# A change to a kernel

A Trainium2 kernel in raw Bass. Each change is traced through the code before it is run; then its result is given, and at the end why.

## The inputs

From the reference program:

~~~python
D_MODEL = 1024
BATCH = 1
SEQ = 1024
DEPTH = 1
DEC_BATCH = 8
DEC_SEQ = 16
PAST_LEN = 512
CHUNK = 64
HEAD_DIM = 64
A_HEADS = 8
A_KV_HEADS = 2
A_GROUP = A_HEADS // A_KV_HEADS
WINDOW = 128
WINDOW_CHUNKS = WINDOW // CHUNK
B_HEADS = 4
B_VDIM = 2 * HEAD_DIM
N_MEM = 256
X_HEADS = 4
X_HEAD_DIM = D_MODEL // X_HEADS
D_FF = 4 * D_MODEL
ROPE_THETA = 10000.0
EPS = 1e-6
Q_BLOCK = 128
A_Q = A_HEADS * HEAD_DIM
A_KV = A_KV_HEADS * HEAD_DIM
B_QK = B_HEADS * 2 * HEAD_DIM
B_V = B_HEADS * B_VDIM
D_IN = A_Q + 2 * A_KV + 2 * B_QK + B_V
D_MIX = A_Q + B_V
kernel_name = "hybrid_swa_sink_diffattn_stream_step"
_drawn_inputs = setup_inputs
def setup_inputs(seed: int = 0) -> dict:
    key = jax.random.key(seed)
    ks = jax.random.split(key, 32)
    f32 = jnp.float32
    nrm = lambda k, shape, scale: jax.random.normal(k, shape, f32) * scale
    gain = lambda k, shape: 1.0 + 0.02 * jax.random.normal(k, shape, f32)
    return {
        "x_prompt": nrm(ks[0], (BATCH, SEQ, D_MODEL), 1.0),
        "x_sample": nrm(ks[1], (DEC_BATCH, DEC_SEQ, D_MODEL), 1.0),
        "cache_swa_k": nrm(ks[2], (DEPTH, DEC_BATCH, WINDOW, A_KV_HEADS, HEAD_DIM), 1.0),
        "cache_swa_v": nrm(ks[3], (DEPTH, DEC_BATCH, WINDOW, A_KV_HEADS, HEAD_DIM), 1.0),
        "cache_diff_k": nrm(ks[4], (DEPTH, DEC_BATCH, PAST_LEN, B_HEADS, 2, HEAD_DIM), 1.0),
        "cache_diff_v": nrm(ks[5], (DEPTH, DEC_BATCH, PAST_LEN, B_HEADS, B_VDIM), 1.0),
        "cache_mem_k": nrm(ks[6], (DEPTH, DEC_BATCH, N_MEM, X_HEADS, X_HEAD_DIM), 1.0),
        "cache_mem_v": nrm(ks[7], (DEPTH, DEC_BATCH, N_MEM, X_HEADS, X_HEAD_DIM), 1.0),
        "mem_prompt": nrm(ks[8], (BATCH, N_MEM, D_MODEL), 1.0),
        "g_attn": gain(ks[9], (DEPTH, D_MODEL)),
        "w_in": nrm(ks[10], (DEPTH, D_MODEL, D_IN), D_MODEL ** -0.5),
        "a_sinks": nrm(ks[11], (DEPTH, A_HEADS), 1.0),
        "lam_q1": nrm(ks[12], (DEPTH, HEAD_DIM), 0.1),
        "lam_k1": nrm(ks[13], (DEPTH, HEAD_DIM), 0.1),
        "lam_q2": nrm(ks[14], (DEPTH, HEAD_DIM), 0.1),
        "lam_k2": nrm(ks[15], (DEPTH, HEAD_DIM), 0.1),
        "g_subln": gain(ks[16], (DEPTH, B_VDIM)),
        "w_out": nrm(ks[17], (DEPTH, D_MIX, D_MODEL), D_MIX ** -0.5),
        "g_mem": gain(ks[18], (DEPTH, D_MODEL)),
        "w_xkv": nrm(ks[19], (DEPTH, D_MODEL, 2 * D_MODEL), D_MODEL ** -0.5),
        "g_cross": gain(ks[20], (DEPTH, D_MODEL)),
        "w_xq": nrm(ks[21], (DEPTH, D_MODEL, D_MODEL), D_MODEL ** -0.5),
        "w_xo": nrm(ks[22], (DEPTH, D_MODEL, D_MODEL), D_MODEL ** -0.5),
        "g_mlp": gain(ks[23], (DEPTH, D_MODEL)),
        "w_up": nrm(ks[24], (DEPTH, D_MODEL, D_FF), D_MODEL ** -0.5),
        "w_down": nrm(ks[25], (DEPTH, D_FF, D_MODEL), D_FF ** -0.5),
        "g_final": gain(ks[26], (D_MODEL,)),
    }
def setup_inputs(seed=0):
    import zlib
    import numpy as np
    out = dict(_drawn_inputs(seed))
    spreads = {}
    factors = {'g_attn': 2.848,
     'a_sinks': 8.0,
     'lam_q2': 8.0,
     'g_subln': 5.172,
     'g_mem': 2.902,
     'g_cross': 8.0,
     'g_mlp': 3.461,
     'g_final': 2.788}
    for name, (base, spread) in spreads.items():
        noise = np.random.default_rng([zlib.crc32(name.encode()), seed]).standard_normal(out[name].shape)
        drawn = base * np.exp(spread * noise) if base else spread * noise
        out[name] = __import__('jax').numpy.asarray(drawn.astype(out[name].dtype))
    for name, factor in factors.items():
        out[name] = (out[name] * factor).astype(out[name].dtype)
    return out
~~~

## The kernel

This version passes the check below. Parts that the changes do not touch are left out, as marked.

~~~python
from contextlib import ExitStack
import concourse.bass as bass
from concourse import mybir
F32 = mybir.dt.float32
F32R = mybir.dt.float32r
ALU = mybir.AluOpType
ACT = mybir.ActivationFunctionType
AX = mybir.AxisListType
P = 128
D = 1024
KD = D // P
SEQ, DECB, DECS = 1024, 8, 16
PT = SEQ // P
TT = PT + 1
# ... lines 15 to 17 left out
NMEM = 256
MT = NMEM // P
UC = 256
UE = KD * UC
DFF = 4 * D
# ... lines 23 to 27 left out
LAM_INIT = 0.2
PAST = 512
SWA = [("swa", t, kv) for t in range(PT) for kv in range(2)]
SWAS = [("swas", b, 0) for b in range(DECB)]
DIFF = [("diff", hd, t) for hd in range(4) for t in range(PT)]
# ... lines 33 to 45 stand in the diff
    for n in counts:
        out.append(out[-1] + n)
    return out
def turn_groups(step):
    kind, x, t = step
# ... lines 51 to 55 left out
H_AT = running(HALVES[s[0]] for s in STEPS)
G_AT = running(turn_groups(s) for s in STEPS)
PREP = {i: [] for i in range(-2, I_END)}
for _t in range(TT):
    PREP[-1].append((("q_swa", _t), _t % 4))
for _g in range(3):
    PREP[-1].append((("k_swa", _g), (TT + _g) % 4))
for _g in range(2):
    PREP[0].append((("kc_swa", _g), 7))
for _b in range(DECB):
    for _g in range(4):
        if _b == 0:
            PREP[I_DIFFS - 5 + _g].append((("kc_diff", _g), 7))
        else:
            PREP[I_DIFFS + _b - 1].append((("kc_diff", 4 * _b + _g), (2, 3, 7)[_g % 3]))
PREP[I_DIFFS - 1] += [(("q8", 0), 7), (("k8", 0), 7)]
for _h in range(4):
    for _g in range(4):
        PREP[I_DIFF - 1 if _h == 0 else I_DIFF + 8 * _h - 5 + _g].append(
            (("head", 4 * _h + _g), (2, 3, 7)[_g % 3] if _h == 0 else 7))
for _g in range(2):
# ... lines 77 to 83 stand in the diff
def prep_before_on_bank(n):
    return max((m for m in range(n) if PREP_LIST[m][2] == PREP_LIST[n][2]), default=None)
def build(nc, a, o):
    ctx = ExitStack()
    with ctx:
        def dram(name, shape):
            return nc.dram_tensor(name, shape, F32).ap()
        def sb(name, shape, dt=F32):
            return ctx.enter_context(nc.sbuf_tensor(name, shape, dt))
        def region(*sets):
            out = []
            for n, tensors in enumerate(sets):
                guards = [nc.sbuf_tensor(*t) for t in tensors]
                if n < len(sets) - 1:
                    out.append([g.__enter__() for g in guards])
                    for g in reversed(guards):
                        g.__exit__(None, None, None)
                else:
                    out.append([ctx.enter_context(g) for g in guards])
            return out
        def sem(name):
            return ctx.enter_context(nc.semaphore(name))
        q_swa_d = dram("q_swa_d", [TOK, 512])
        q_diff_d = dram("q_diff_d", [TOK, 512])
        kv_swa_d = dram("kv_swa_d", [TOK, 256])
        mix_d = dram("mix_d", [TOK, D])
# ... lines 110 to 117 stand in the diff
        sumsq = sb("sumsq", [P, 40])
        rstd = sb("rstd", [P, 40])
        mhalf = sb("mhalf", [P, 4])
        pick = sb("pick", [P, 64])
        pick_c = sb("pick_c", [P, 2, 64])
        side = sb("side", [P, 2])
        lam_in = sb("lam_in", [P, 4, HD])
        lam_p = sb("lam_p", [P, 2, HD])
        lam_s = sb("lam_s", [P, 2])
        lam_e = sb("lam_e", [P, 2])
        neg_lam = sb("neg_lam", [P, 1])
        lam_row = sb("lam_row", [P, 1])
        sink = sb("sink", [P, 8])
        sink_row = sb("sink_row", [P, 1])
        neg_sink = sb("neg_sink", [P, 8])
        neg_sink_row = sb("neg_sink_row", [P, 1])
        subln = sb("subln", [P, P])
        negmax = sb("negmax", [P, 4, 4])
        den = sb("den", [P, 4, 4])
        esink = sb("esink", [P, 4, 4])
        rden = sb("rden", [P, 4, 4])
        ratio = sb("ratio", [P, 4, 1])
        osum = sb("osum", [P, 4, 4])
        ovar = sb("ovar", [P, 4, 4])
        orstd = sb("orstd", [P, 4, 4])
        osum8 = sb("osum8", [P, 4])
        ovar8 = sb("ovar8", [P, 4])
        orstd8 = sb("orstd8", [P, 4])
        oscale = sb("oscale", [P, 4])
        junk = sb("junk", [P, P])
        (q_raw,), (ostage,), (qx_stage,), (p_x, pt_x, zx), (sq, hid_hi, hid_lo) = region(
# ... lines 149 to 155 left out
        (x_in, rope_tab, rope_a, rope_b, stage), (v_x, kt_x, v_x2), (h,) = region(
# ... lines 157 to 159 left out
            [("h", [P, TT, D], F32)])
        (xt_hi, xt_lo), = region(
            [("xt_hi", [P, KD, TOK], F32R), ("xt_lo", [P, KD, TOK], F32R)])
# ... lines 163 to 175 left out
        zd = part(2304, DECB, 4, P)
# ... lines 177 to 185 left out
        zs = part(Y + 8192, DECB, P)
        kc_swa = part(Y + 9216, DECB, P)
        vc_swa = part(Y + 10240, DECB, P)
        ktc_swa = part(Y + 11264, DECB, P)
        vn_swa = part(Y + 12288, DECB, P)
        head_q, head_k, head_v = ([part(Y + 8192 * p + 1024 * n, PT, P) for p in range(2)] for n in range(3))
        qt_head = [part(Y + 4096 + 2048 * p, 1024) for p in range(2)]
        kt_head = [part(Y + 5120 + 2048 * p, 1024) for p in range(2)]
# ... lines 194 to 201 stand in the diff
        s_ident = sem("s_ident")
        s_const = sem("s_const")
        s_mhalf = sem("s_mhalf")
        s_lam = sem("s_lam")
        s_lame = sem("s_lame")
        s_raw = [sem("s_raw0"), sem("s_raw1")]
        s_whi = sem("s_whi")
        s_wlo = sem("s_wlo")
# ... lines 210 to 218 left out
        s_xt = sem("s_xt")
        s_gemm = sem("s_gemm")
        s_evac = sem("s_evac")
        s_rope = sem("s_rope")
        s_store = [sem(f"s_store{i}") for i in range(4)]
# ... lines 224 to 237 stand in the diff
        s_prep = sem("s_prep")
        s_prepev = sem("s_prepev")
        s_sc = sem("s_sc")
        s_mask = sem("s_mask")
        s_rowmax = sem("s_rowmax")
# ... lines 243 to 248 left out
        s_av = sem("s_av")
# ... lines 250 to 272 left out
        U_KV, U_IN, U_OUT, U_XQ, U_XO, U_MLP = 0, 8, 17, 21, 25, 29
# ... lines 274 to 276 left out
        Q_KV, Q_IN, Q_OUT, Q_XQ, Q_XO = 0, 16, 97, 133, 157
# ... lines 278 to 301 left out
        mem_k, mem_v = (o[n].rearrange("l b n h d -> (l b n) (h d)") for n in ("mem_k_prompt", "mem_v_prompt"))
# ... lines 303 to 338 left out
        for q in [*range(Q_OUT), *range(Q_XQ, Q_XO)]:
            store_count[q % 4] += 16 * len(stores(q))
            store_goal[q] = store_count[q % 4]
            if q == Q_OUT - 1:
                stored_in = list(store_count)
# ... lines 344 to 386 left out
        def _(sp):
            def load_unit(u):
                if u >= 2:
                    sp.wait_ge(s_wlo, u - 1)
                sp.dma_start(w_raw[:, u % 2, :].rearrange("p (k n) -> p k n", k=KD), units[u])\
                    .then_inc(s_raw[u % 2], 16)
            def load_tile(f, src):
                if f >= 4:
                    sp.wait_ge(s_xs, f - 3)
                sp.dma_start(x_in[:, f % 4, :], src).then_inc(s_x[f % 4], 16)
            def load_gain(name):
                g = a[name] if name == "g_final" else a[name][0]
                sp.dma_start(gain[:, :], g.partition_broadcast(P)).then_inc(s_gain, 16)
# ... lines 400 to 403 left out
            for t in range(MT):
                load_tile(F_MEM + t, a["mem_prompt"][0, t * P:(t + 1) * P, :])
            load_unit(0)
            load_unit(1)
# ... lines 408 to 410 left out
            for n, name in enumerate(("lam_q1", "lam_k1", "lam_q2", "lam_k2")):
# ... lines 412 to 417 left out
            for u in range(2, U_IN + 1):
                load_unit(u)
            sp.wait_ge(s_xs, MT)
            load_gain("g_attn")
            load_unit(U_IN + 1)
            for t in range(2, TT):
                load_tile(F_N1 + t, x_tile(t))
            for u in range(U_IN + 2, U_IN + 7):
                load_unit(u)
            for q in range(Q_IN + 3 * TT - 4, Q_IN + 3 * TT):
                sp.wait_ge(s_store[q % 4], store_goal[q])
# ... lines 429 to 435 stand in the diff
            sp.dma_start(kc_swa, a["cache_swa_k"].rearrange("l b s h d -> s (l b) (h d)")).then_inc(s_swa_in, 16)
            sp.dma_start(vc_swa, a["cache_swa_v"].rearrange("l b s h d -> s (l b) (h d)")).then_inc(s_swa_in, 16)
            sp.dma_start(vn_swa[0:DECS], kv_swa_d[SEQ:TOK, P:2 * P].rearrange("(b q) n -> q b n", q=DECS))\
                .then_inc(s_swa_in, 16)
            def load_stream_keys(b):
                if b >= 2:
                    sp.wait_ge(s_prep, PREP_NO[("kc_diff", 4 * (b - 2) + 3)] + 1)
                sp.dma_start(kc_diff[b % 2], a["cache_diff_k"][0, b].rearrange("(t p) h c d -> p t (h c d)", p=P))\
                    .then_inc(s_kd[b % 2], 16)
            def load_stream_values(b):
                sp.wait_ge(s_av, I_DIFFS if b < 2 else I_DIFFS + b - 1)
# ... lines 447 to 449 left out
            def load_head(hd, parts):
                cs = slice(hd * P, (hd + 1) * P)
                for n in parts:
                    dst, src = ((head_q, q_diff_d[0:SEQ, cs]), (head_k, dk_p[:, cs]), (head_v, dv_p[:, cs]))[n]
                    sp.dma_start(dst[hd % 2], src.rearrange("(t p) n -> p t n", p=P)).then_inc(s_head_in[hd % 2], 16)
            load_stream_keys(0)
            load_stream_keys(1)
            for i in range(4):
# ... lines 458 to 465 stand in the diff
            for b in range(2, DECB - 2):
                load_stream_keys(b + 1)
                load_stream_values(b)
            load_stream_keys(DECB - 1)
            sp.wait_ge(s_prep, PREP_NO[("kc_diff", 4 * 6 + 3)] + 1)
            load_head(0, (0, 1))
            sp.wait_ge(s_prep, PREP_NO[("kc_diff", 4 * 7 + 3)] + 1)
            load_head(0, (2,))
            load_stream_values(DECB - 2)
            load_stream_values(DECB - 1)
            sp.wait_ge(s_av, I_DIFF)
            load_head(1, (0, 1, 2))
            sp.wait_ge(s_out, I_DIFF)
            for t in range(PT - 1):
                sp.dma_start(h[:, t, :], x_tile(t)).then_inc(s_h, 16)
            for hd in range(2, 4):
                sp.wait_ge(s_av, I_DIFF + 8 * (hd - 1))
# ... lines 483 to 495 left out
            sp.wait_ge(s_av, I_X)
            sp.wait_ge(s_out, I_X)
            for t in range(PT - 1, TT):
                sp.dma_start(h[:, t, :], x_tile(t)).then_inc(s_h, 16)
            for t in range(2, TT):
                load_mix(t)
# ... lines 502 to 552 stand in the diff
            w_up, w_down = a["w_up"][0], a["w_down"][0]
            up_rows = w_up.rearrange("(k p) n -> p k n", p=P)
            down_rows = w_down.rearrange("(k p) n -> p k n", p=P)
            def load_up(g):
                sp.wait_ge(s_wlo, g * 2 + (U_MLP - 1))
                sp.dma_start(w_raw[:, 1, :].rearrange("p (k n) -> p k n", k=KD),
                             up_rows[:, :, bass.ds(g * UC, UC)]).then_inc(s_raw[1], 16)
            def load_down(g):
                sp.wait_ge(s_wlo, g * 2 + U_MLP)
# ... lines 562 to 577 left out
        def _(pool):
            pool.memset(mhalf[:, :], -0.5).then_inc(s_mhalf, 1)
            pool.wait_ge(s_mhalf, 1)
            for dst, src in ((sk_s, "cache_swa_k"), (sv_s, "cache_swa_v")):
                old = a[src].rearrange("l b s h d -> (l b) s (h d)")
                pool.dma_start(dst[:, 0:P - DECS, :], old[:, DECS:P, :]).then_inc(s_cache, 16)
            def rsqrt(f):
                n = norm_no(f)
                pool.wait_ge(s_sq, n + 1)
                pool.tensor_scalar(rstd[:, n:n + 1], sumsq[:, n:n + 1], 1.0 / D, EPS, ALU.mult, ALU.add).then_inc(s_var, 1)
                pool.wait_ge(s_var, n + 1)
                pool.tensor_tensor(rstd[:, n:n + 1], rstd[:, n:n + 1], mhalf[:, 0:1], ALU.pow).then_inc(s_rstd, 1)
            def store(q):
                pool.wait_ge(s_evac, q + 1)
                src = stage if q < Q_XQ else qx_stage
                for dst, part in stores(q):
# ... lines 594 to 596 left out
                    pool.dma_start(dst, staged).then_inc(s_store[q % 4], 16)
# ... lines 598 to 609 left out
            pool.wait_ge(s_gemm, Q_OUT)
# ... lines 611 to 629 left out
            for i in range(I_X + 3):
                if i == I_SWAS + 1:
                    pool.wait_ge(s_sc, H_AT[I_SWAS])
# ... lines 633 to 654 left out
            for i in range(4):
                pool.wait_ge(s_store[i], store_count[i])
        @block.scalar
        def _(act):
            def copy(out, in_, **kw):
                return nc.scalar.activation(out, in_, ACT.Copy, **kw)
            def split_hi(u):
                act.wait_ge(s_raw[u % 2], 16 * (u // 2 + 1))
                if u >= 3:
                    act.wait_ge(s_gemm, last_step(u - 3) + 1)
                copy(w_hi[:, wslot(u), :], w_raw[:, u % 2, :]).then_inc(s_whi, 1)
# ... lines 666 to 688 left out
            for t in range(TT):
                if t + 1 < TT:
                    square(F_N1 + t + 1)
                if t == 0:
                    act.wait_ge(s_gemm, Q_IN)
# ... lines 694 to 700 left out
            def prep_out(n):
                what, k = PREP_LIST[n][1]
                src = ps[PREP_LIST[n][2]]
                blocks = src.rearrange("p (k t) -> p k t", k=4)
                act.wait_ge(s_prep, n + 1)
                if what == "q_swa" and k < PT:
                    last = copy(qt_swa[:, :, k * P:(k + 1) * P], blocks, scale=HD ** -0.5)
                elif what == "q_swa":
                    act.wait_ge(s_zero, 1)
                    for hd in range(8):
                        rows = slice(64 * (hd // 4), 64 * (hd // 4) + 64)
                        last = copy(zs[rows, :, 16 * hd:16 * hd + 16],
                                    blocks[rows, hd % 4, :].rearrange("p (b q) -> p b q", q=DECS), scale=HD ** -0.5)
                elif what == "k_swa":
                    w = min(4, TT - 4 * k) * P
                    last = copy(kt_swa[:, 512 * k:512 * k + w], src[:, 0:w])
                elif what == "kc_swa":
                    last = copy(ktc_swa[:, 4 * k:4 * k + 4, :], blocks)
                elif what == "head":
                    hd, g = divmod(k, 4)
                    dst = (qt_head if g < 2 else kt_head)[hd % 2]
                    last = copy(dst[:, 512 * (g % 2):512 * (g % 2) + 512], src, scale=HD ** -0.5 if g < 2 else 1.0)
                elif what == "q8":
                    act.wait_ge(s_zero, 2)
                    for hd in range(4):
                        for c in range(2):
                            rows = slice(64 * c, 64 * c + 64)
                            at = 32 * hd + 16 * c
                            last = copy(zd[rows, :, hd, at:at + 16],
                                        blocks[rows, hd, :].rearrange("p (b q) -> p b q", q=DECS), scale=HD ** -0.5)
                elif what == "k8":
                    last = copy(kt8, blocks)
                elif what == "mix8":
                    last = copy(mix8[:, 512 * k:512 * k + 512], src)
                elif what == "kc_diff":
                    b, kb = divmod(k, 4)
                    last = copy(ktc_diff[b % 2][:, :, kb * P:(kb + 1) * P], blocks)
# ... lines 738 to 744 stand in the diff
                dst = turned[:, i % 2, :] if i < I_X else pt_x[:, i % 2, :]
                if i >= 2:
                    act.wait_ge(s_av, i - 1)
                for g in range(turn_groups(STEPS[i])):
                    n = G_AT[i] + g
                    src = ps[4 + n % 2]
                    act.wait_ge(s_pt, n + 1)
                    if kind == "swas":
                        copy(dst[:, 0:P], src[:, 0:P])
                        last = copy(dst[0:DECS, P:2 * P], src[0:DECS, P:2 * P])
                    elif kind == "diffs":
                        copy(dst[:, 0:256], src[:, 0:256])
                        last = copy(dst[0:DECS, 256:320], src[0:DECS, 256:320])
                    else:
# ... lines 759 to 763 left out
                        last = copy(dst[:, 512 * g:512 * g + w], src[:, 0:w])
                    last.then_inc(s_at, 1)
            def exps(i):
                kind, x, y = STEPS[i]
                if i >= 2:
                    act.wait_ge(s_pt, G_AT[i - 1])
                for j in range(HALVES[kind]):
                    s, p = score_parts(i, j), prob_parts(i, j)
                    act.wait_ge(s_negmax, H_AT[i] + j + 1)
# ... lines 773 to 781 left out
            def out_act(i):
                kind, x, y = STEPS[i]
                if kind == "diff":
                    act.wait_ge(s_av, i + 1)
                    nc.scalar.activation(junk[:, :], out_bank(i)[:, 0:P], ACT.Square, scale=rden[:, i % 4, 0:1],
                                         accum_out=osum[:, i % 4, 0:1]).then_inc(s_osq, 1)
                if kind == "cross":
                    act.wait_ge(s_av, i + 1)
                    copy(xt_hi[:, 4 * y:4 * y + 4, x * P:(x + 1) * P],
                         out_bank(i).rearrange("p (k t) -> p k t", k=4)).then_inc(s_ohi, 1)
                if kind == "crosss":
                    act.wait_ge(s_av, i + 1)
                    copy(xt_hi[:, :, SEQ + 32 * x:SEQ + 32 * x + 32],
                         out_bank(i)[:, 0:256].rearrange("p (k t) -> p k t", k=KD)).then_inc(s_ohi, 1)
            def attention(before, first, end):
                for what, _ in PREP[before]:
                    prep_out(PREP_NO[what])
                for i in range(first, end + 3):
                    if i == I_DIFF + 8:
                        act.wait_ge(s_prepev, PREP_NO[("mix8", 1)] + 1)
                        for hd in range(4):
                            last = nc.scalar.activation(gain[:, hd * P:(hd + 1) * P], mix8[:, 512 + hd * P:512 + (hd + 1) * P],
                                                        ACT.Square, accum_out=osum8[:, hd:hd + 1])
                        last.then_inc(s_mix8q, 1)
                    if first <= i - 3 < end:
                        out_act(i - 3)
                    if first <= i - 2 < end:
                        turned_out(i - 2)
                    if i < end:
                        for what, _ in PREP[i]:
# ... lines 812 to 817 stand in the diff
                    act.wait_ge(s_out, I_X)
                turned_hi(F_MIX + t, t * P)
                if t == 4:
                    split_hi(U_OUT + 2)
            split_hi(U_OUT + 3)
            split_hi(U_XQ)
# ... lines 824 to 829 left out
            for u in range(U_XQ + 1, U_XO + 2):
                split_hi(u)
            act.wait_ge(s_gemm, Q_XO)
            attention(*PHASES[1])
            for u in range(U_XO + 2, U_MLP):
                split_hi(u)
            def split_up_hi(g, s, used):
                act.wait_ge(s_raw[1], g * 16 + 16 * ((U_MLP + 1) // 2))
                act.wait_ge(*used)
                copy(w_hi[:, s, :], w_raw[:, 1, :]).then_inc(s_whi, 1)
            def split_down_hi(g, used):
                act.wait_ge(s_raw[0], g * 16 + 16 * ((U_MLP + 1) // 2 + 1))
                act.wait_ge(*used)
                copy(w_hi[:, 2, :], w_raw[:, 0, :]).then_inc(s_whi, 1)
# ... lines 844 to 886 left out
        def _(dve):
# ... lines 888 to 893 left out
            def split_lo(u):
                dve.wait_ge(s_whi, u + 1)
                V.tensor_tensor(w_lo[:, wslot(u), :], w_raw[:, u % 2, :], w_hi[:, wslot(u), :].bitcast(F32),
                                ALU.subtract).then_inc(s_wlo, 1)
# ... lines 898 to 912 left out
            def finish_projection(q):
                bank = ps[q % 4]
                dve.wait_ge(s_gemm, q + 1)
                if q >= 4:
                    dve.wait_ge(s_store[q % 4], store_goal[q - 4])
# ... lines 918 to 936 left out
            def add_residual(q, first):
                c, t = divmod(q - first, TT)
                dst = h[:, t, c * UC:(c + 1) * UC]
                dve.wait_ge(s_gemm, q + 1)
                V.tensor_tensor(dst, dst, ps[q % 4][:, 0:UC], ALU.add).then_inc(s_evac, 1)
            def stage_cross_queries(q):
                dve.wait_ge(s_gemm, q + 1)
                if q >= Q_XQ + 4:
                    dve.wait_ge(s_store[q % 4], store_goal[q - 4])
# ... lines 946 to 982 left out
            def row_max(i):
                kind, x, y = STEPS[i]
                for j in range(HALVES[kind]):
                    s = score_parts(i, j)
                    dve.wait_ge(s_sc, H_AT[i] + j + 1)
# ... lines 988 to 1032 left out
            def out_dve(i):
                kind, x, y = STEPS[i]
                bank = out_bank(i)
                if kind in ("swa", "swas", "diffs"):
                    dve.wait_ge(s_av, i + 1)
# ... lines 1038 to 1047 left out
                elif kind == "swas":
                    for kv in range(2):
                        for par in range(2):
                            src = bank[64 * kv:64 * kv + 64, 0:P].rearrange("p (j r q) -> p j r q", r=2, q=DECS)
                            last = V.tensor_copy(
                                mix_t[64 * par:64 * par + 64, 2 * kv:2 * kv + 2, x * DECS:(x + 1) * DECS],
                                src[:, 2 * kv:2 * kv + 2, par, :])
# ... lines 1055 to 1057 left out
                else:
                    dve.wait_ge(s_ohi, i - I_X + 1)
                    if kind == "cross":
                        src = bank.rearrange("p (k t) -> p k t", k=4)
                        where = (slice(None), slice(4 * y, 4 * y + 4), slice(x * P, (x + 1) * P))
                    else:
                        src = bank[:, 0:256].rearrange("p (k t) -> p k t", k=KD)
                        where = (slice(None), slice(0, KD), slice(SEQ + 32 * x, SEQ + 32 * x + 32))
                    last = V.tensor_tensor(xt_lo[where], src, xt_hi[where].bitcast(F32), ALU.subtract)
                last.then_inc(s_out, 1)
            def attention(before, first, end):
                for i in range(first, end + 3):
                    if i == I_DIFF + 10:
                        dve.wait_ge(s_mix8r, 1)
                        for hd in range(4):
                            part8 = mix8[:, 512 + hd * P:512 + (hd + 1) * P]
# ... lines 1074 to 1082 stand in the diff
                    if first <= i - 3 < end:
                        out_dve(i - 3)
                    if first <= i - 1 < end:
                        combine(i - 1)
                    if i < end:
                        row_max(i)
            attention(*PHASES[0])
            dve.wait_ge(s_h, 16 * TT)
            for t in range(TT):
# ... lines 1092 to 1094 left out
                if t == 4:
                    split_lo(U_OUT + 2)
            for q in range(Q_OUT + TT - 1, Q_XQ):
                add_residual(q, Q_OUT)
                c, t = divmod(q - Q_OUT, TT)
                if t == 0 and 1 <= c < 3:
                    split_lo(U_OUT + c + 2)
# ... lines 1102 to 1109 left out
            for q in range(Q_XQ + 4, Q_XO):
                c, r = divmod(q - Q_XQ, 6)
                if r == (4 if c == 0 else 1):
                    split_lo(U_XQ + 1 + c)
                stage_cross_queries(q)
            split_lo(U_XO + 1)
# ... lines 1116 to 1125 stand in the diff
                dve.wait_ge(s_whi, no)
                V.tensor_tensor(w_lo[:, s, :], w_raw[:, raw, :], w_hi[:, s, :].bitcast(F32), ALU.subtract)\
                    .then_inc(s_wlo, 1)
            def hidden(ci, parity):
                for b in range(GF):
# ... lines 1131 to 1182 left out
        def _(pe):
            mm = nc.tensor.matmul
# ... lines 1185 to 1199 left out
            def project(q, u, tok):
# ... lines 1201 to 1207 left out
                last.then_inc(s_gemm, 1)
            def project_all(first_q, first_u, count, feed):
                if feed is not None:
                    turn(feed)
                for c in range(count):
                    pe.wait_ge(s_wlo, first_u + c + 1)
# ... lines 1214 to 1228 left out
            for c in range(8):
                pe.wait_ge(s_wlo, U_KV + c + 1)
                if c == 0:
                    pe.wait_ge(s_xt, 2 * MT)
# ... lines 1233 to 1235 left out
            def prep(n):
                _, (what, k), b = PREP_LIST[n]
# ... lines 1238 to 1241 left out
                if what == "q_swa":
                    blocks = [q_raw[:, k, P * g:P * (g + 1)] for g in range(4)]
                elif what == "k_swa":
                    count = min(4, TT - 4 * k)
                    blocks = [kv_all[:, 4 * k + g, 0:P] for g in range(count)]
                elif what == "kc_swa":
                    pe.wait_ge(s_swa_in, 48)
                    blocks = [kc_swa[:, 4 * k + g, :] for g in range(4)]
                elif what == "head":
                    hd, g = divmod(k, 4)
# ... lines 1252 to 1254 left out
                    blocks = [raw[:, 4 * (g % 2) + x, :] for x in range(4)]
                elif what in ("q8", "k8"):
                    pe.wait_ge(s_q8, 32)
                    raw = q8 if what == "q8" else k8
                    blocks = [raw[:, P * x:P * (x + 1)] for x in range(4)]
                elif what == "mix8":
                    pe.wait_ge(s_out, I_DIFF)
                    blocks = [mix_t[:, 4 * k + x, :] for x in range(4)]
                elif what == "kc_diff":
                    b_, kb = divmod(k, 4)
                    if k == 4:
                        pe.wait_ge(s_exp, H_AT[I_DIFFS])
                    if kb == 0:
                        pe.wait_ge(s_kd[b_ % 2], 16 * (b_ // 2 + 1))
                    blocks = [kc_diff[b_ % 2][:, kb, P * x:P * (x + 1)] for x in range(4)]
# ... lines 1270 to 1277 stand in the diff
            def scores(i):
                kind, x, y = STEPS[i]
                back = 1 if kind == "diffs" or (kind == "diff" and (y >= 4 or y == 0)) else 2
                if i >= back and i not in (I_X, I_X + 1):
                    pe.wait_ge(s_exp, H_AT[i - back + 1])
                if i == 0:
                    pe.wait_ge(s_prepev, PREP_NO[("k_swa", 2)] + 1)
                if i == I_SWAS:
                    pe.wait_ge(s_prepev, PREP_NO[("kc_swa", 1)] + 1)
                if kind == "diff" and y == 0:
                    pe.wait_ge(s_prepev, PREP_NO[("head", 4 * x + 3)] + 1)
                if kind == "diffs":
                    pe.wait_ge(s_prepev, PREP_NO[("kc_diff", 4 * x + 3) if x else ("k8", 0)] + 1)
# ... lines 1291 to 1297 stand in the diff
                for j in range(HALVES[kind]):
                    s = score_parts(i, j)
                    if kind == "swa":
                        rows = slice(64 * y, 64 * y + 64)
                        first = max(x - 1, 0)
                        for g in range(2):
                            last = mm(s[:, g, P * (first - x + 1):NMEM], qt_swa[rows, 2 * j + g, x * P:(x + 1) * P],
                                      kt_swa[rows, first * P:(x + 1) * P], start=True, stop=True)
                    elif kind == "swas":
                        mm(s[:, 0, 0:P], zs[:, x, :], ktc_swa[:, x, :], start=True, stop=True)
                        last = mm(s[:, 0, P:P + DECS], zs[:, x, :],
                                  kt_swa[:, SEQ + x * DECS:SEQ + (x + 1) * DECS], start=True, stop=True)
                    elif kind == "diff":
                        rows = slice(64 * j, 64 * j + 64)
                        n = (y + 1) * P
                        for k0 in range(0, n, 512):
                            k1 = min(n, k0 + 512)
                            last = mm(s[:, 0, k0:k1], qt_head[x % 2][rows, y * P:(y + 1) * P],
                                      kt_head[x % 2][rows, k0:k1], start=True, stop=True)
                    elif kind == "diffs":
                        for hd in range(4):
                            mm(s[:, 0, 0:PAST], zd[:, x, hd, :], ktc_diff[x % 2][:, hd, :],
                               start=(hd == 0), stop=(hd == 3))
                        for hd in range(4):
                            last = mm(s[:, 0, PAST:PAST + DECS], zd[:, x, hd, :],
                                      kt8[:, hd, x * DECS:(x + 1) * DECS], start=(hd == 0), stop=(hd == 3))
                    elif kind == "cross":
# ... lines 1325 to 1331 stand in the diff
                            b = 2 * x + r
# ... lines 1333 to 1339 stand in the diff
                kind, x, y = STEPS[i]
                pe.wait_ge(s_comb, i + 1)
                p = probs[:, i % 2, :] if i < I_X else p_x[:, i % 2, :]
                if kind == "swa":
                    blocks = [2 * k + 1 for k in range(4)] if x == 0 else list(range(8))
                else:
                    blocks = list(range({"diff": y + 1, "cross": 4, "crosss": 2}.get(kind, 0)))
                for g in range(turn_groups(STEPS[i])):
# ... lines 1348 to 1354 left out
                    elif kind == "diffs":
                        for kb in range(4):
                            mm(b[:, 64 * kb:64 * kb + 64], p[:, kb * P:(kb + 1) * P], pick_c[:, i % 2, :],
                               start=True, stop=True)
                        last = mm(b[0:DECS, 256:320], p[:, PAST:PAST + DECS], pick_c[:, i % 2, :],
                                  start=True, stop=True)
                    else:
                        for k, blk in enumerate(blocks[4 * g:4 * g + 4]):
                            last = tr(b[:, k * P:(k + 1) * P], p[:, blk * P:(blk + 1) * P], ident[:, :])
                    last.then_inc(s_pt, 1)
            def values(i):
                kind, x, y = STEPS[i]
                pe.wait_ge(s_at, G_AT[i + 1])
                if i < I_X:
# ... lines 1369 to 1373 left out
                pt = turned[:, i % 2, :] if i < I_X else pt_x[:, i % 2, :]
                if kind == "swa":
                    kbs = [1] if x == 0 else [0, 1]
                    for g in range(4):
                        for kb in kbs:
                            blk = g if x == 0 else 2 * g + kb
                            last = mm(out[:, 64 * g:64 * g + 64], pt[:, blk * P:(blk + 1) * P],
                                      kv_all[:, x - 1 + kb, P + 64 * y:P + 64 * y + 64],
                                      start=(kb == kbs[0]), stop=(kb == 1))
                elif kind == "swas":
                    mm(out[:, 0:P], vc_swa[:, x, :], pt[:, 0:P], start=True, stop=False)
                    last = mm(out[:, 0:P], vn_swa[0:DECS, x, :], pt[0:DECS, P:2 * P], start=False, stop=True)
                elif kind == "diff":
                    for kb in range(y + 1):
                        last = mm(out[:, 0:P], pt[:, kb * P:(kb + 1) * P], head_v[x % 2][:, kb, :],
                                  start=(kb == 0), stop=(kb == y))
                elif kind == "diffs":
                    pe.wait_ge(s_vd[x % 2], 32 * (x // 2 + 1))
                    for hd in range(4):
                        cs = slice(hd * P, (hd + 1) * P)
                        for kb in range(4):
                            mm(out[:, 16 * hd:16 * hd + 16], vc_diff[x % 2][:, kb, cs],
                               pt[:, 64 * kb + 16 * hd:64 * kb + 16 * hd + 16], start=(kb == 0), stop=False)
                        last = mm(out[:, 16 * hd:16 * hd + 16], vn_diff[x % 2][0:DECS, cs],
# ... lines 1398 to 1404 stand in the diff
                            for kb in range(MT):
                                last = mm(out[:, k * P:(k + 1) * P],
                                          v_mem(0, kb)[:, (4 * y + k) * P:(4 * y + k + 1) * P],
                                          pt[:, (2 * g + kb) * P:(2 * g + kb + 1) * P],
                                          start=(kb == 0), stop=(kb == MT - 1))
# ... lines 1410 to 1416 stand in the diff
                                last = mm(out[:, 32 * k + 16 * r:32 * k + 16 * r + 16],
                                          v_mem(m, kb)[:, k * P:(k + 1) * P], pt[:, at:at + 16],
                                          start=(kb == 0), stop=(kb == MT - 1))
                last.then_inc(s_av, 1)
            def attention(before, first, end):
                for what, _ in PREP[before]:
                    prep(PREP_NO[what])
                for i in range(first, end + 2):
                    if i < end:
                        scores(i)
                        for what, _ in PREP[i]:
                            prep(PREP_NO[what])
                    if first <= i - 2 < end:
                        values(i - 2)
                    if first <= i - 1 < end:
# ... lines 1432 to 1436 left out
            pe.wait_ge(s_out, I_X)
            pe.wait_ge(s_at, G_AT[I_X])
            project_all(Q_OUT, U_OUT, 4, F_MIX)
            turn(F_N2)
            for c in range(4):
                pe.wait_ge(s_wlo, U_XQ + c + 1)
# ... lines 1443 to 1452 left out
            pe.wait_ge(s_evac, Q_XO)
# ... lines 1454 to 1477 left out
            def group(g, odd):
                pe.wait_ge(s_wlo, g * 2 + (U_MLP + 1))
                up(g * 3, (3 * odd) % 2, odd, 0, g * 6 - 2)
                up(g * 3 + 1, (3 * odd + 1) % 2, odd, 1, g * 6)
                pe.wait_ge(s_wlo, g * 2 + (U_MLP + 2))
# ... lines 1483 to 1487 left out
            for c in range(3):
# ... lines 1489 to 1491 left out
                if c == 0:
                    pe.wait_ge(s_evac, Q_END)
                    pe.wait_ge(s_wlo, U_MLP + 1)
                if c == 2:
                    pe.wait_ge(s_wlo, U_MLP + 2)
# ... lines 1497 to 1543 left out
~~~

## The check

Each version is built for the chip and then run in the instruction-level simulator with its race detector on. The run must end, and the outputs must be finite and agree with the reference within bounds. A version can fail by a data race, a semaphore race, a deadlock, NaN or inf, wrong values, a read of memory that it has not written, or a refusal by the build. The simulator fills memory that was never written with NaN and refuses most reads of bytes that still belong to an earlier tile.

## Change 1, to the kernel above

~~~diff
--- before.py
+++ after.py
@@ -33,13 +33,14 @@
 DIFFS = [("diffs", b, 0) for b in range(DECB)]
 CROSS = [("cross", t, pair) for t in range(PT) for pair in range(2)]
 CROSSS = [("crosss", pr, 0) for pr in range(DECB // 2)]
-STEPS = SWA + SWAS + DIFFS + DIFF + CROSS + CROSSS
+MIXED = [s for n, c in enumerate(CROSS) for s in ([c, CROSSS[n // 4]] if n % 4 == 1 else [c])]
+STEPS = SWA + SWAS + DIFFS + DIFF + MIXED
 I_SWAS = len(SWA)
 I_DIFFS = I_SWAS + len(SWAS)
 I_DIFF = I_DIFFS + len(DIFFS)
 I_X = I_DIFF + len(DIFF)
-I_XS = I_X + len(CROSS)
 I_END = len(STEPS)
+STEP_NO = {s: i for i, s in enumerate(STEPS)}
 HALVES = {"swa": 2, "swas": 1, "diff": 2, "diffs": 1, "cross": 1, "crosss": 1}
 def running(counts):
     out = [0]
@@ -77,7 +78,8 @@
     PREP[I_DIFF + 5 + _g].append((("mix8", _g), 7))
 for _m in range(DECB + 1):
     for _g in range(4):
-        PREP[-2 if _m == 0 else I_XS - 1 + (_m - 1) // 2].append((("k_x", 4 * _m + _g), 2 + _g % 2))
+        _i = -2 if _m < 3 else STEP_NO[CROSSS[(_m - 3) // 2]] + (4 * ((_m - 3) % 2) + _g) // 2
+        PREP[_i].append((("k_x", 4 * _m + _g), 2 + _g % 2))
 _ORDER = [-1, *range(I_X), -2, *range(I_X, I_END)]
 PREP_LIST = [(i, what, bank) for i in _ORDER for what, bank in PREP[i]]
 PREP_NO = {what: n for n, (_, what, _) in enumerate(PREP_LIST)}
@@ -110,8 +112,8 @@
         qx_d = dram("qx_d", [D, TOK])
         h1_d = dram("h1_d", [TOK, D])
         w_raw = sb("w_raw", [P, 2, UE])
-        w_hi = sb("w_hi", [P, 3, UE], F32R)
-        w_lo = sb("w_lo", [P, 3, UE], F32R)
+        (w_idle,), (w_hi, w_lo) = region(
+            [("w_idle", [P, 6, UE], F32)], [("w_hi", [P, 3, UE], F32R), ("w_lo", [P, 3, UE], F32R)])
         scaled = sb("scaled", [P, 2, D])
         gain = sb("gain", [P, D])
         ident = sb("ident", [P, P])
@@ -194,8 +196,20 @@
         mix8 = scaled[:, 1, :]
         mix_t = gain[:, :].rearrange("p (k t) -> p k t", k=KD)
         kraws = [w_raw[:, n, :].rearrange("p (t n) -> p t n", t=MT) for n in range(2)]
+        free_hi, free_lo = w_idle[:, 0, :], w_idle[:, 3, :]
         def v_mem(m, kb):
-            return v_x[:, m % 3, kb, :] if m % 3 < 2 else (v_x2, gain)[kb][:, :]
+            if m == 0:
+                return v_x[:, 0, kb, :]
+            return (v_x[:, 1, kb, :], free_hi[:, kb * D:(kb + 1) * D], (v_x2, gain)[kb][:, :])[(m - 1) % 3]
+        def k_mem(m):
+            if m == 0:
+                return kt_x[:, 0]
+            return (kt_x[:, 1], free_lo.rearrange("p (k n) -> p k n", k=KD))[(m - 1) % 2]
+        def k_raw(m):
+            return v_x[:, 1] if m == 0 else kraws[(m - 1) % 2]
+        def sem_of(sems, m):
+            n = len(sems) - 1
+            return (sems[n], 1) if m == 0 else (sems[(m - 1) % n], (m - 1) // n + 1)
         qx = [scaled[:, p, :].rearrange("p (k t) -> p k t", k=KD) for p in range(2)]
         banks = ctx.enter_context(nc.psum_tensor("banks", [P, 8 * 512], F32))
         ps = [banks[:, 512 * i:512 * i + 512] for i in range(8)]
@@ -224,14 +238,15 @@
         s_cache = sem("s_cache")
         s_h = sem("s_h")
         s_h1 = sem("s_h1")
+        s_hback = [sem(f"s_hback{t}") for t in range(TT)]
         s_q_in = sem("s_q_in")
         s_swa_in = sem("s_swa_in")
         s_head_in = [sem("s_head_in0"), sem("s_head_in1")]
         s_q8 = sem("s_q8")
         s_kd = [sem("s_kd0"), sem("s_kd1")]
         s_vd = [sem("s_vd0"), sem("s_vd1")]
-        s_kx = [sem("s_kx0"), sem("s_kx1")]
-        s_vx = [sem(f"s_vx{i}") for i in range(3)]
+        s_kx = [sem(f"s_kx{i}") for i in range(3)]
+        s_vx = [sem(f"s_vx{i}") for i in range(4)]
         s_qx = [sem("s_qx0"), sem("s_qx1")]
         s_zero = sem("s_zero")
         s_zx = sem("s_zx")
@@ -429,7 +444,7 @@
             sp.wait_ge(s_xs, F_MIX)
             sp.dma_start(q_raw[:, :, :], q_swa_d.rearrange("(t p) n -> p t n", p=P)).then_inc(s_q_in, 16)
             sp.dma_start(kv_all, kv_swa_d.rearrange("(t p) n -> p t n", p=P)).then_inc(s_q_in, 16)
-            for u in range(U_IN + 7, U_OUT + 1):
+            for u in range(U_IN + 7, U_OUT + 3):
                 load_unit(u)
             sp.wait_ge(s_gemm, Q_OUT)
             sp.wait_ge(s_evac, Q_OUT)
@@ -458,8 +473,7 @@
                 sp.wait_ge(s_store[i], stored_in[i])
             sp.dma_start(q8, q_diff_d[SEQ:TOK, :]).then_inc(s_q8, 16)
             sp.dma_start(k8, dk_s).then_inc(s_q8, 16)
-            for u in range(U_OUT + 1, U_XQ):
-                load_unit(u)
+            load_unit(U_OUT + 3)
             load_stream_keys(2)
             load_stream_values(0)
             load_stream_values(1)
@@ -502,51 +516,64 @@
             load_unit(U_XQ)
             sp.wait_ge(s_evac, Q_XQ)
             sp.dma_start(h1_d.rearrange("(t p) n -> p t n", p=P), h[:, :, :]).then_inc(s_h1, 16)
-            for u in range(U_XQ + 1, U_XO + 2):
+            def load_memory_keys(m):
+                if m >= 3:
+                    sp.wait_ge(s_prep, PREP_NO[("k_x", 4 * (m - 2) + 3)] + 1)
+                src = mem_k if m == 0 else a["cache_mem_k"][0, m - 1].rearrange("s h d -> s (h d)")
+                sp.dma_start(k_raw(m), src.rearrange("(t p) n -> p t n", p=P)).then_inc(sem_of(s_kx, m)[0], 16)
+            def load_memory_values(m):
+                if m == 1:
+                    sp.wait_ge(s_prep, PREP_NO[("k_x", 3)] + 1)
+                if m >= 4:
+                    sp.wait_ge(s_av, STEP_NO[CROSSS[(m - 4) // 2]] + 1)
+                src = mem_v if m == 0 else a["cache_mem_v"][0, m - 1].rearrange("s h d -> s (h d)")
+                for kb in range(MT):
+                    sp.dma_start(v_mem(m, kb), src[kb * P:(kb + 1) * P, :]).then_inc(sem_of(s_vx, m)[0], 16)
+            def load_queries(t):
+                n = (t + 1) % TT
+                if n == 2:
+                    sp.wait_ge(s_zx, 2)
+                if n > 2:
+                    sp.wait_ge(s_sc, H_AT[STEP_NO[("cross", t - 2, 1)] + 1])
+                sp.dma_start(qx[n % 2], qx_d[:, t * P:(t + 1) * P].rearrange("(k p) t -> p k t", p=P))\
+                    .then_inc(s_qx[n % 2], 16)
+            for u in range(U_XQ + 1, U_XQ + 3):
                 load_unit(u)
             sp.wait_ge(s_h1, 16)
             sp.wait_ge(s_xs, norm_no(F_N3))
+            load_memory_keys(0)
+            load_memory_values(0)
+            for u in range(U_XQ + 3, U_XO + 2):
+                load_unit(u)
+            sp.wait_ge(s_wlo, U_XO + 2)
+            load_memory_keys(1)
+            load_memory_keys(2)
             for i in range(4):
                 sp.wait_ge(s_store[i], store_count[i])
-            def load_memory_keys(m):
-                if m >= 2:
-                    sp.wait_ge(s_prep, PREP_NO[("k_x", 4 * (m - 2) + 3)] + 1)
-                src = mem_k if m == 0 else a["cache_mem_k"][0, m - 1].rearrange("s h d -> s (h d)")
-                sp.dma_start(kraws[m % 2], src.rearrange("(t p) n -> p t n", p=P)).then_inc(s_kx[m % 2], 16)
-            def load_memory_values(m):
-                if m == 3:
-                    sp.wait_ge(s_av, I_XS)
-                if m >= 4:
-                    sp.wait_ge(s_av, I_XS + (m - 4) // 2 + 1)
-                src = mem_v if m == 0 else a["cache_mem_v"][0, m - 1].rearrange("s h d -> s (h d)")
-                for kb in range(MT):
-                    sp.dma_start(v_mem(m, kb), src[kb * P:(kb + 1) * P, :]).then_inc(s_vx[m % 3], 16)
-            def load_queries(t):
-                if t >= 2:
-                    sp.wait_ge(s_sc, H_AT[I_X + 2 * (t - 1)])
-                sp.dma_start(qx[t % 2], qx_d[:, t * P:(t + 1) * P].rearrange("(k p) t -> p k t", p=P))\
-                    .then_inc(s_qx[t % 2], 16)
-            sp.wait_ge(s_wlo, U_XO + 2)
-            load_memory_keys(0)
+            sp.wait_ge(s_gemm, Q_XO)
+            load_queries(TT - 1)
             load_queries(0)
             load_queries(1)
-            load_memory_values(0)
-            load_memory_keys(1)
             load_memory_values(1)
-            load_memory_keys(2)
             load_memory_values(2)
-            for t in range(2, TT):
-                load_queries(t)
-            for m in (3, 4, 5, 6):
-                load_memory_keys(m)
+            load_memory_keys(3)
+            load_memory_keys(4)
             load_memory_values(3)
-            load_memory_keys(7)
-            load_memory_keys(8)
-            for m in range(4, DECB + 1):
-                load_memory_values(m)
+            for p in range(1, DECB // 2):
+                load_queries(2 * p)
+                load_memory_values(2 * p + 2)
+                if p == 1:
+                    load_memory_values(5)
+                if p == 2:
+                    load_memory_values(7)
+                load_queries(2 * p + 1)
+                if p < 3:
+                    load_memory_keys(2 * p + 3)
+                    load_memory_keys(2 * p + 4)
             sp.wait_ge(s_av, I_END)
             sp.wait_ge(s_prepev, len(PREP_LIST))
-            sp.dma_start(h[:, :, :], h1_d.rearrange("(t p) n -> p t n", p=P)).then_inc(s_h, 16)
+            for t in range(TT):
+                sp.dma_start(h[:, t, :], h1_d[t * P:(t + 1) * P, :]).then_inc(s_hback[t], 16)
             load_gain("g_mlp")
             for u in range(U_XO + 2, U_MLP):
                 load_unit(u)
@@ -738,7 +765,7 @@
                 else:
                     m, g = divmod(k, 4)
                     kb, j = divmod(g, 2)
-                    last = copy(kt_x[:, m % 2, 4 * j:4 * j + 4, kb * P:(kb + 1) * P], blocks)
+                    last = copy(k_mem(m)[:, 4 * j:4 * j + 4, kb * P:(kb + 1) * P], blocks)
                 last.then_inc(s_prepev, 1)
             def turned_out(i):
                 kind, x, y = STEPS[i]
@@ -812,6 +839,8 @@
                             prep_out(PREP_NO[what])
                     if i < end:
                         exps(i)
+            for i in range(4):
+                act.wait_ge(s_store[i], stored_in[i])
             attention(*PHASES[0])
             for t in range(TT):
                 if t == 0:
@@ -1074,9 +1103,9 @@
                             last = V.scalar_tensor_tensor(part8, part8, orstd8[:, hd:hd + 1], subln[:, :],
                                                           ALU.mult, ALU.mult)
                         last.then_inc(s_mix8, 1)
-                    if i == I_XS:
+                    if i == I_X:
                         row(V.memset(zx[:, :, :, :], 0.0))
-                        dve.wait_ge(s_qx[0], 16 * 5)
+                        dve.wait_ge(s_qx[0], 16)
                         src = qx[0].rearrange("p k (b r q) -> p k b r q", r=2, q=DECS)
                         for r in range(2):
                             V.tensor_copy(zx[:, :, r::2, 16 * r:16 * r + 16], src[:, :, :, r, :]).then_inc(s_zx, 1)
@@ -1116,10 +1145,11 @@
             for i in range(4):
                 dve.wait_ge(s_store[i], store_count[i])
             attention(*PHASES[1])
-            dve.wait_ge(s_h, 16 * (TT + 1))
             for q in range(Q_XO, Q_END):
+                c, t = divmod(q - Q_XO, TT)
+                if c == 0:
+                    dve.wait_ge(s_hback[t], 16)
                 add_residual(q, Q_XO)
-                c, t = divmod(q - Q_XO, TT)
                 if t == 0 and 1 <= c < 3:
                     split_lo(U_XO + c + 1)
             def split_mlp_lo(no, s, raw):
@@ -1270,8 +1300,9 @@
                 else:
                     m, g = divmod(k, 4)
                     kb, j = divmod(g, 2)
-                    pe.wait_ge(s_kx[m % 2], 16 * (m // 2 + 1))
-                    blocks = [kraws[m % 2][:, kb, P * (4 * j + x):P * (4 * j + x + 1)] for x in range(4)]
+                    loaded, count_k = sem_of(s_kx, m)
+                    pe.wait_ge(loaded, 16 * count_k)
+                    blocks = [k_raw(m)[:, kb, P * (4 * j + x):P * (4 * j + x + 1)] for x in range(4)]
                 for g, blk in enumerate(blocks):
                     last = tr(ps[b][:, g * P:(g + 1) * P], blk, ident[:, :])
                 last.then_inc(s_prep, 1)
@@ -1291,7 +1322,7 @@
                 if i == I_X:
                     pe.wait_ge(s_prepev, PREP_NO[("k_x", 3)] + 1)
                 if kind == "cross" and y == 0:
-                    pe.wait_ge(s_qx[x % 2], 16 * (x // 2 + 1))
+                    pe.wait_ge(s_qx[(x + 1) % 2], 16 * ((x + 1) // 2 + 1))
                 if kind == "crosss":
                     pe.wait_ge(s_prepev, PREP_NO[("k_x", 4 * (2 * x + 2) + 3)] + 1)
                     pe.wait_ge(s_zx, 2)
@@ -1325,7 +1356,7 @@
                         for g in range(2):
                             for db in range(2):
                                 k = 4 * y + 2 * g + db
-                                last = mm(s[:, g, :], qx[x % 2][:, k, :], kt_x[:, 0, k, :],
+                                last = mm(s[:, g, :], qx[(x + 1) % 2][:, k, :], k_mem(0)[:, k, :],
                                           start=(db == 0), stop=(db == 1))
                     else:
                         for r in range(2):
@@ -1333,7 +1364,7 @@
                             for hd in range(4):
                                 for db in range(2):
                                     k = 2 * hd + db
-                                    last = mm(s[32 * hd:32 * hd + 32, 0, :], zx[:, k, b, :], kt_x[:, (b + 1) % 2, k, :],
+                                    last = mm(s[32 * hd:32 * hd + 32, 0, :], zx[:, k, b, :], k_mem(b + 1)[:, k, :],
                                               start=(r == 0 and db == 0), stop=(r == 1 and db == 1))
                     last.then_inc(s_sc, 1)
             def turn_probs(i):
@@ -1398,7 +1429,8 @@
                                   pt[0:DECS, 256 + 16 * hd:256 + 16 * hd + 16], start=False, stop=True)
                 elif kind == "cross":
                     if i == I_X:
-                        pe.wait_ge(s_vx[0], 32)
+                        loaded, _ = sem_of(s_vx, 0)
+                        pe.wait_ge(loaded, 16 * MT)
                     for g in range(2):
                         for db in range(2):
                             k = 2 * g + db
@@ -1410,7 +1442,8 @@
                 else:
                     for r in range(2):
                         m = 2 * x + r + 1
-                        pe.wait_ge(s_vx[m % 3], 32 * (m // 3 + 1))
+                        loaded, count_v = sem_of(s_vx, m)
+                        pe.wait_ge(loaded, 16 * MT * count_v)
                         for k in range(KD):
                             for kb in range(MT):
                                 at = kb * P + 32 * (k // 2) + 16 * r
~~~

### Trace

1. Hunks in order.
- `STEPS` ends in `MIXED`, `I_XS` goes, `STEP_NO` is new.
- `PREP` for `k_x` is redistributed, banks 2 and 3 kept.
- `w_hi`/`w_lo` gain a shared alias `w_idle`. `v_mem`, `k_mem`, `k_raw` and `sem_of` are new or changed.
- Semaphores: nine `s_hback`, `s_kx` 2 to 3, `s_vx` 3 to 4.
- SP: units 18 and 19 load earlier, memory loads are reordered, and `h` returns tile by tile.
- ACT: waits on `s_store` before phase 0, and writes `k_mem(m)`.
- DVE: `zx` is built at `I_X`, with `s_hback` waits.
- PE: new semaphores, qx parity and key/value slots.

2. Step order. `n % 4 == 1` holds at n=1,5,9,13. With X=`I_X`: X+0,1 are cross t0; X+2 is S0; X+3,4 t1; X+5,6 t2; X+7 S1; X+8,9 t3; X+10,11 t4; X+12 S2; X+13,14 t5; X+15,16 t6; X+17 S3; X+18,19 t7. The length stays at 20. Whether an omitted line still names `I_XS` cannot be seen.

3. Preps. m=0,1,2 go to -2. m=3 lands at X+2,X+2,X+3,X+3 and m=4 at X+4,X+4,X+5,X+5. m=5,6 span X+7..X+10, and m=7,8 span X+12..X+15. Sx needs m=2x+1 and 2x+2: S1 at X+7 needs m=4, ready after X+5; S3 at X+17 needs m=8, ready after X+15. `("k_x", 4 * (2 * x + 2) + 3)` waits for exactly that, and drains are in list order.

4. Do preps on banks 2 and 3 hit cross scores? `score_parts` is left out. The old code, however, placed m=1,2 at `I_XS - 1`, right after a cross step's scores, with that step and the one before still unread, on both banks 2 and 3. It passed, and two neighbouring indices cover both parities, so cross scores live elsewhere. Projection banks 0..3 are released by `pe.wait_ge(s_evac, Q_XO)`.

5. Alias layout. `w_idle` is [P,6,2048] F32 and the second set is 3+3 slots of 4-byte elements, so index 0 is `w_hi` slot 0 and index 3 is `w_lo` slot 0. No bytes are added. `free_hi[:, kb*D:...]` covers 2×1024; `free_lo` becomes [P,8,256], the shape of `kt_x[:, 1]`. `wslot` is unseen, but `split_hi` waits for `last_step(u - 3)`, consistent with u%3. Units 25 and 26 then hold slots 1 and 2, and slot 0 held unit 24.

6. Is slot 0 free when written? SP writes `free_hi` (m=2 values) after `sp.wait_ge(s_gemm, Q_XO)` and `s_wlo >= 27`. ACT writes `free_lo` in phase 1 after `act.wait_ge(s_gemm, Q_XO)`. Unit 27 refills slot 0 only once its raw load has run, behind `s_av >= I_END`. Both ends are fenced.

7. Key slots. m=1,3,5,7 use `kt_x[:,1]` and m=2,4,6,8 use `free_lo`. ACT writes m=3 after its `s_prep`, and PE issues that prep after `scores(X+2)`, the reader of m=1. Matmuls complete in program order, as the Trainium skill's TensorE page states, so that read is over. m=5 follows scores S1 at X+7, and m=7 follows S2 at X+12.

8. Raw keys. m=0 sits in `v_x[:,1]`, which overlays `h`. SP first waits `s_h1 >= 16` and `s_xs >= norm_no(F_N3)`, so the DRAM copy and the second norm have finished with `h`. Values m=1 overwrite `v_x[:,1]` after prep `("k_x", 3)`. m=1,2 go to `w_raw` after `s_wlo >= 27`; m=3 waits prep 7, m=4 prep 11, m=5 prep 15. Does reading `mem_k` this early outrun its store? SP waited for `stored_in` in phase 0, and that covers every q below `Q_OUT`.

9. Value slots. m=1,4,7 share `v_x[:,1]`; 2,5,8 `free_hi`; 3,6 `v_x2`/`gain`. m=4 and 5 wait for S0, reader of 1 and 2; m=6 and 7 for S1, reader of 3 and 4; m=8 for S2, reader of 5. The thresholds on `s_vx` are m=1:32, m=4:64, m=7:96 on [0]; m=0 has [3] alone. Each later increment is behind the reader's `s_av`, so no wait is met by a mixed count. `s_kx[0]` goes 16,32,48,64 behind preps likewise.

10. Queries. t=8 gives n=0, qx[0]; t=0 n=1, qx[1]; t=1 n=2, qx[0] after `s_zx >= 2`. DVE waits `s_qx[0] >= 16`, and the second increment cannot come before its copies. PE for x=0 waits s_qx[1]>=16, x=1 s_qx[0]>=32, x=7 s_qx[0]>=80, which are five loads: 8,1,3,5,7. t=2 waits cross(0,1), the last reader of qx[1]; t=3 waits cross(1,1).

11. `zx` shares its region with `qx_stage`, which `p_x` overlays. DVE waits all `store_count` values before phase 1, and ACT's `p_x` writes follow `s_negmax` from DVE, so the staging bytes are done.

12. Does the SP order lock up? Queries(1) needs DVE's copies, which need only queries(8), loaded before it. Values(4) wait s_av>=X+3, met in PE iteration X+4, whose needs (t1, prep m=4) are already loaded. Prep m=5 at X+7 needs keys(5), behind queries(3) (scores X+4) and prep m=3 (X+3). Values(6) wait iteration X+9, which needs t3 and keys 6, both loaded. Prep m=7 at X+12 needs keys(7), behind values(6),(7), reached in X+9. Values(8) wait iteration X+14; t6 for X+15 was issued before it, and t7 for X+18 waits for scores X+14. No cycle.

13. Earlier units 18 and 19. Load 19 waits s_wlo>=18. The old code loaded unit 20 (s_wlo>=19) ahead of stream keys 2, needed inside phase 0, and DVE's printed attention holds no split. So units 17 and 18 are split before phase 0, and load 19 can proceed. What is lost is the chain from `stored_in` through unit 18's raw load to ACT. The new ACT waits restore it. PE's `scores(0)` needs `s_prepev` from ACT, so DVE's first row maximum follows too. Pool's stores do not depend on ACT's attention, so this wait does not hang. Later `s_store` increments belong to phase XQ, after it.

14. Units 24..26 now load after the `s_xs` wait. ACT's printed order puts splits 22..26 after the omitted norm lines, and PE turns `F_N2` before projecting. Units 22 and 23 are already requested. DVE lines 1102 to 1109 are unseen; nothing printed needs unit 24 before the norms.

15. `h` return. Each tile loads after `s_av >= I_END` and all `s_prepev`. The first nine q's have c=0, t=0..8, each waiting its own `s_hback[t] >= 16`; later c's reuse landed tiles.

16. Operands: PE reads F32 SBUF views; ACT writes PSUM to SBUF in F32; both are legal. Eleven semaphores are added and the hardware has 256; the total is not visible.

17. Forecast: no fault found in printed lines. The riskiest new access is the `free_lo`/`free_hi` reuse of weight slot 0, closed by the `s_gemm, Q_XO` waits. Residual doubt lies in omitted lines: `wslot`, `score_parts`, and lines that relied on the moved loads.

Verdict before the run: it passes the check (chance of passing: 86 in 100).

### Result

The version deadlocked.

~~~text
DeadlockException: Deadlock detected!
simulate(): machine quiescent with 37 timeline(s) still parked — deadlock:
  core 0 I-2093: parked on SemWait { wait: SyncWait { sync_type: semaphore, id: 173, ant_name: Some("s_av"), wait_mode: sem_ge_imm, wait_value: Some(63), wait_reg: None }, receive_overhead_ns: 8 }
  core 0 I-212: parked on SemWait { wait: SyncWait { sync_type: semaphore, id: 173, ant_name: Some("s_av"), wait_mode: sem_ge_imm, wait_value: Some(64), wait_reg: None }, receive_overhead_ns: 0 }
  core 0 I-4496: parked on SemWait { wait: SyncWait { sync_type: semaphore, id: 158, ant_name: Some("s_qx0"), wait_mode: sem_ge_imm, wait_value: Some(16), wait_reg: None }, receive_overhead_ns: 7 }
  core 0 I-912: parked on SemWait { wait: SyncWait { sync_type: semaphore, id: 179, ant_name: Some("s_out"), wait_mode: sem_ge_imm, wait_value: Some(62), wait_reg: None }, receive_overhead_ns: 8 }
  core 0 I-9777: parked on SemWait { wait: SyncWait { sync_type: semaphore, id: 179, ant_name: Some("s_out"), wait_mode: sem_ge_imm, wait_value: Some(62), wait_reg: None }, receive_overhead_ns: 29 }
[cut]
~~~

## Trying a fix

DVE is parked on `s_qx0 >= 16`, the wait in the block under `if i == I_X:`. `attention` loops over `range(first, end + 3)`, so phase 0, whose end is `I_X` = 16+8+8+32 = 64, also reaches i = 64, 65 and 66. The old index `I_XS` = 80 occurred in phase 1 only; the changed condition fires in phase 0's tail too. There DVE waits before `out_dve(61)`, so `s_out` stays at 61 and the waits for 62 park. The waits for `s_av` 63 and 64, the latter SP's `I_X` wait, never pass, so SP never reaches `load_queries(TT - 1)`. The repair must build `zx` once, in the attention call that starts at `I_X`. Moving the query load earlier would leave phase 0 building `zx` too. Other printed uses of `I_X` inside `scores` and `values` are bounded by `end`.

~~~diff
--- before.py
+++ after.py
@@ -1104,5 +1104,5 @@
                                                           ALU.mult, ALU.mult)
                         last.then_inc(s_mix8, 1)
-                    if i == I_X:
+                    if first == i == I_X:
                         row(V.memset(zx[:, :, :, :], 0.0))
                         dve.wait_ge(s_qx[0], 16)
~~~

Phase 0 starts at 0, so its tail skips the block and drains steps 61 to 63. Phase 1 starts at `I_X` and builds `zx` once, after every `store_count` wait, with two increments of `s_zx` as its waiters expect. SP loads query tile 8 without needing any phase 1 result from DVE. No space or semaphore is added. The remaining risk is a fault hidden by the early stop: bank sharing between mixed preps and scores, or left-out row bookkeeping. Chance of passing: 85 in 100.

The patched version passed the check.

The pass confirms that the unguarded phase 0 hit caused the deadlock; the patched version was not run on a chip. The patch cures the fault. It adds no wait and keeps every part of the change, and no second place needs mending in the printed lines. Moving the query load earlier was not run. That phase 0 starts at 0 is inferred, because the lines that define `PHASES` are left out.

## Why change 1 failed

A test on `i` alone in a pipelined loop holds in every call whose range contains the value, drain iterations included, and a wait inside it must be satisfiable at each hit. This follows from `for i in range(first, end + 3)`. Before the change, the trigger at step 80 lay beyond phase 0's last iteration, 66.

The printed lines show the cycle, except for lines left out, among them the bounds in `PHASES`, PE's call of `turn_probs` and the body of `combine`. SP's wait for `s_av` at 64 needs `values(63)`, which needs `combine(63)`, and that comes after the wait in DVE's order. The load that would release DVE comes after SP's wait. A chip would hang too: the Trainium skill's page on debugging hangs lists unsatisfiable semaphore waits as a cause.

The trace in hindsight. Step 12 asked "Does the SP order lock up?" and closed with "No cycle." It walked only phase 1. Step 10 likewise wrote "DVE waits `s_qx[0] >= 16`" on the assumption that the block runs once, at phase 1's start. Step 11 rested on the same assumption: "DVE waits all `store_count` values before phase 1" does not cover a `zx` memset reached in phase 0.

Step 2 listed the steps from X onward but did not compare `I_X` with the earlier call's loop bounds. The later calls in the same loop body are guarded by `first <= i - 3 < end`, `first <= i - 1 < end` and `if i < end`, while `if i == I_X:` has no such guard. That phase 0 ends at `I_X` can be inferred from SP's wait `sp.wait_ge(s_av, I_X)` ahead of the last of the output projection's `h` and mix loads. Step 17's "Residual doubt lies in omitted lines" looked in the wrong place, because the fault sat in printed ones. The slot and threshold counts of steps 3, 7, 9 and 10 hold.

To carry over. When a one-time block in a software-pipelined loop is retriggered at a phase's first index, evaluate the bare `i ==` test over every call of the loop, drain iterations included. Then check whether its semaphore can be raised at each hit.
